# A change to a kernel

A Trainium2 kernel in Tile. Each change is traced through the code before it is run; then its result is given, and at the end why.

## The inputs

From the reference program:

~~~python
D_MODEL = 2048
BATCH = 1
SEQ = 256
DEPTH = 2
HEAD_DIM = 128
BLOCK = 128
WINDOW = 128
RMS_EPS = 1e-6
NEG_INF = -1e30
SWA_HEADS = 8
SWA_KV_HEADS = 2
SWA_WIDTH = SWA_HEADS * HEAD_DIM
SWA_KV_WIDTH = SWA_KV_HEADS * HEAD_DIM
MLA_HEADS = 4
MLA_NOPE_DIM = 128
MLA_ROPE_DIM = 64
MLA_V_DIM = 128
MLA_Q_RANK = 384
MLA_KV_RANK = 256
MLA_WIDTH = MLA_HEADS * MLA_V_DIM
ROPE_THETA = 10000.0
DIFF_HEADS = 4
DIFF_QK_DIM = 64
DIFF_V_DIM = 128
DIFF_QK_WIDTH = DIFF_HEADS * 2 * DIFF_QK_DIM
DIFF_WIDTH = DIFF_HEADS * DIFF_V_DIM
D_MIX = SWA_WIDTH + MLA_WIDTH + DIFF_WIDTH
SPLIT_SIZES = (SWA_WIDTH, SWA_KV_WIDTH, SWA_KV_WIDTH, SWA_WIDTH,
               MLA_Q_RANK, MLA_KV_RANK, MLA_ROPE_DIM, MLA_WIDTH,
               DIFF_QK_WIDTH, DIFF_QK_WIDTH, DIFF_WIDTH, DIFF_WIDTH)
SPLIT_OFFSETS = tuple(int(o) for o in np.cumsum(SPLIT_SIZES)[:-1])
D_IN = int(sum(SPLIT_SIZES))
kernel_name = "hymba_swa_mla_diff_encoder"
_drawn_inputs = setup_inputs
def setup_inputs(seed: int = 0) -> dict:
    key = jax.random.key(seed)
    ks = jax.random.split(key, 16)
    f32 = jnp.float32
    nrm = lambda k, shape, sc: jax.random.normal(k, shape, dtype=f32) * sc
    return {
        "x": nrm(ks[0], (BATCH, SEQ, D_MODEL), 1.0),
        "positions": jnp.arange(SEQ, dtype=jnp.int32),
        "norm_g": 1.0 + nrm(ks[1], (DEPTH, D_MODEL), 0.02),
        "w_in": nrm(ks[2], (DEPTH, D_MODEL, D_IN), D_MODEL ** -0.5),
        "swa_sink": nrm(ks[3], (DEPTH, SWA_HEADS), 0.5),
        "mla_q_norm": 1.0 + nrm(ks[4], (DEPTH, MLA_Q_RANK), 0.02),
        "mla_w_uq": nrm(ks[5], (DEPTH, MLA_Q_RANK, MLA_HEADS * (MLA_NOPE_DIM + MLA_ROPE_DIM)), MLA_Q_RANK ** -0.5),
        "mla_kv_norm": 1.0 + nrm(ks[6], (DEPTH, MLA_KV_RANK), 0.02),
        "mla_w_ukv": nrm(ks[7], (DEPTH, MLA_KV_RANK, MLA_HEADS * (MLA_NOPE_DIM + MLA_V_DIM)), MLA_KV_RANK ** -0.5),
        "diff_lambda": nrm(ks[8], (DEPTH, 4, DIFF_QK_DIM), 0.1),
        "diff_subln": 1.0 + nrm(ks[9], (DEPTH, DIFF_V_DIM), 0.02),
        "w_out": nrm(ks[10], (DEPTH, D_MIX, D_MODEL), D_MIX ** -0.5),
        "final_norm": 1.0 + nrm(ks[11], (D_MODEL,), 0.02),
    }
def setup_inputs(seed=0):
    import zlib
    import numpy as np
    out = dict(_drawn_inputs(seed))
    spreads = {}
    factors = {'norm_g': 3.994,
     'swa_sink': 64.0,
     'mla_q_norm': 8.0,
     'mla_kv_norm': 8.0,
     'diff_lambda': 3.736,
     'diff_subln': 8.0,
     'final_norm': 8.455}
    for name, (base, spread) in spreads.items():
        noise = np.random.default_rng([zlib.crc32(name.encode()), seed]).standard_normal(out[name].shape)
        drawn = base * np.exp(spread * noise) if base else spread * noise
        out[name] = __import__('jax').numpy.asarray(drawn.astype(out[name].dtype))
    for name, factor in factors.items():
        out[name] = (out[name] * factor).astype(out[name].dtype)
    return out
~~~

## The kernel

This version passes the check below. Parts that the changes do not touch are left out, as marked.

~~~python
# ... lines 1 to 6 stand in the diff
from concourse import mybir
from concourse._compat import with_exitstack
from concourse.masks import make_identity
F32 = mybir.dt.float32
F32R = mybir.dt.float32r
I32 = mybir.dt.int32
AF = mybir.ActivationFunctionType
ALU = mybir.AluOpType
AX = mybir.AxisListType
P = 128
D = 2048
S = 256
NT = S // P
DEPTH = 2
NK = D // P
# ... lines 22 to 24 left out
QR, KVR, RD, ND = 384, 256, 64, 128
AQ, AK, AV, AG, BL, BG, CQ, CK, CV, CG = 0, 1024, 1280, 1536, 2560, 3264, 3776, 4288, 4800, 5312
# ... lines 27 to 35 left out
def turn_parts():
# ... lines 37 to 39 left out
    for n in range(5):
        at = bits - 2 - 12 * (n + 1)
# ... lines 42 to 45 left out
def trunk(ctx, tc, x, positions, norm_g, w_in, swa_sink, mla_q_norm, mla_w_uq, mla_kv_norm, mla_w_ukv,
          diff_lambda, diff_subln, w_out, final_norm, rope_inv, out):
    nc = tc.nc
    ctx.enter_context(nc.allow_non_contiguous_dma(reason="small vectors"))
    pool = lambda name, bufs=1, **kw: ctx.enter_context(tc.tile_pool(name=name, bufs=bufs, **kw))
    const = pool("const")
    keep = pool("keep")
    wts = pool("wts")
    work = pool("work")
# ... lines 55 to 87 stand in the diff
    n_loaded = [0]
    n_split = [0]
    def load(n):
        p = pieces[n]
        p["raw"] = wts.tile([P] + p["shape"], F32, tag="raw", bufs=4, name=f"raw{n}")
        nc.sync.dma_start(p["raw"], p["src"])
    def split(n):
        p = pieces[n]
        p["hi"] = wts.tile([P] + p["shape"], F32R, tag="whi", bufs=3, name=f"whi{n}")
        p["lo"] = wts.tile([P] + p["shape"], F32R, tag="wlo", bufs=3, name=f"wlo{n}")
        raw = p.pop("raw")
        nc.scalar.activation(p["hi"], raw, AF.Copy)
        nc.vector.tensor_tensor(p["lo"], raw, p["hi"].bitcast(F32), ALU.subtract)
    def halves(hi, lo, src, sub_src=None):
# ... lines 102 to 110 stand in the diff
    gsub = const.tile([P, DEPTH], F32, name="gsub")
    lam = const.tile([P, DEPTH], F32, name="lam")
# ... lines 113 to 119 stand in the diff
        ang = work.tile([P, NT, H], F32, tag="y32", bufs=1, name="ang")
        for t in range(NT):
            nc.vector.tensor_scalar(ang[:, t, :], inv, pf[:, t:t + 1], None, ALU.mult)
        ah = small.tile([P, NT, H], F32R, tag="ah", bufs=1, name="ah")
        al = small.tile([P, NT, H], F32, tag="al", bufs=1, name="al")
# ... lines 125 to 132 stand in the diff
        MAGIC = 1.5 * 2.0 ** 23
        nc.vector.tensor_scalar(whole, prod, MAGIC, MAGIC, ALU.add, ALU.subtract)
        nc.vector.tensor_tensor(prod, prod, whole, ALU.subtract)
        turn = small.tile([P, 2, NT * H], F32, tag="turn", bufs=1, name="turn")
        nc.vector.tensor_reduce(turn[:, 1, :], prod.rearrange("p n f -> p f n"), AX.X, ALU.add)
        nc.vector.tensor_scalar(whole[:, 0, :], turn[:, 1, :], MAGIC, MAGIC, ALU.add, ALU.subtract)
        nc.vector.tensor_tensor(turn[:, 1, :], turn[:, 1, :], whole[:, 0, :], ALU.subtract)
        nc.vector.tensor_scalar(turn[:, 0, :], turn[:, 1, :], 0.25, None, ALU.add)
        nc.vector.tensor_scalar(whole[:, 1, :], turn[:, 0, :], MAGIC, MAGIC, ALU.add, ALU.subtract)
# ... lines 142 to 149 stand in the diff
                ti = work.tile([P, w], I32, tag="qf", bufs=2, name=f"pi{nm}{part}")
                nc.vector.tensor_scalar(ti, src, arg, None, op)
                tf = (small if w == NT else work).tile([P, w], F32, tag=f"pf{nm}{part}" if w == NT else "kf", bufs=1 if w == NT else 2, name=f"pf{nm}{part}")
                nc.vector.tensor_copy(tf, ti)
                sp[nm + part] = tf
        for t in range(NT):
            dl = work.tile([P, S], F32, tag="qf", bufs=2, name=f"dl{t}")
            nc.vector.tensor_scalar(dl, sp["rl"], sp["cl"][:, t:t + 1], None, ALU.subtract)
            nc.vector.tensor_scalar(dist[:, t, :], sp["rh"], sp["ch"][:, t:t + 1], 65536.0, ALU.subtract, ALU.mult)
            nc.vector.tensor_tensor(dist[:, t, :], dist[:, t, :], dl, ALU.add)
# ... lines 160 to 165 stand in the diff
        nc.vector.tensor_reduce(ls, pr, AX.X, ALU.add)
# ... lines 167 to 180 stand in the diff
        nc.vector.tensor_scalar(t, t, -0.5, 1.5, ALU.mult, ALU.add)
        nc.vector.tensor_tensor(r, y, t, ALU.mult)
        return r
    class Layer:
        pass
    def mm3(ps, lhi, llo, rhi, rlo, first, last):
        nc.tensor.matmul(ps, lhi, rhi, start=first, stop=False)
        nc.tensor.matmul(ps, lhi, rlo, start=False, stop=False)
# ... lines 189 to 229 stand in the diff
            nc.vector.tensor_copy(rb, L.r[:, t:t + 1].broadcast_to([P, P]))
            nc.tensor.transpose(ps[:, t * P:(t + 1) * P], rb, ident)
        L.R = keep.tile([P, S], F32, tag="R", name=f"R{L.l}")
        nc.scalar.copy(L.R, ps)
    def proj_a(L, w, c0, n, nkt, evac):
        st = {}
        step = nkt
        for k0 in range(0, NK, step):
            def use(p, k0=k0):
                if k0 == 0:
                    st["ps"] = [acc.tile([P, 512], F32, tag="acc", name=f"pa{L.l}_{c0}_{t}") for t in range(NT)]
                for t in range(NT):
                    for kk in range(step):
                        k = k0 + kk
                        hi, lo = L.h[k]
                        mm3(st["ps"][t][:, :n], hi[:, t * P:(t + 1) * P], lo[:, t * P:(t + 1) * P],
                            p["hi"][:, kk, :], p["lo"][:, kk, :], k == 0, k == NK - 1)
                if k0 + step == NK:
                    for t in range(NT):
                        evac(t, st["ps"][t][:, :n])
            piece(w[k0 * P:(k0 + step) * P, c0:c0 + n].rearrange("(k p) c -> p k c", p=P), [step, n], use)
    def proj_t(L, w, c0, evac):
        st = {}
        for k0 in range(0, NK, 4):
            def use(p, k0=k0):
                if k0 == 0:
                    st["ps"] = [acc.tile([P, 512], F32, tag="acc", name=f"pt{L.l}_{c0}_{f}") for f in range(2)]
                for f in range(2):
                    for kk in range(4):
                        k = k0 + kk
                        hi, lo = L.h[k]
                        fs = slice(f * P, (f + 1) * P)
                        mm3(st["ps"][f][:, :S], p["hi"][:, kk, fs], p["lo"][:, kk, fs], hi, lo, k == 0, k == NK - 1)
                    if k0 + 4 == NK:
                        evac(f, st["ps"][f][:, :S])
            piece(w[k0 * P:(k0 + 4) * P, c0:c0 + 2 * P].rearrange("(k p) c -> p k c", p=P), [4, 2 * P], use)
    def evac_qk(L, dst, i, ps, scale, tag):
        f = work.tile([P, S], F32, tag=tag + "f", bufs=2, name=f"{tag}f{L.l}_{i}")
        nc.vector.scalar_tensor_tensor(f, ps, scale, L.R, ALU.mult, ALU.mult)
        hi = work.tile([P, S], F32R, tag=tag + "h", bufs=4, name=f"{tag}h{L.l}_{i}")
        lo = work.tile([P, S], F32R, tag=tag + "l", bufs=4, name=f"{tag}l{L.l}_{i}")
        halves(hi, lo, f)
        dst[i] = (hi, lo)
    def evac_gate(L, dst, i, ps):
        g = work.tile([P, S], F32, tag="gate", bufs=4, name=f"g{L.l}_{i}")
# ... lines 275 to 287 stand in the diff
        if scaled:
            nc.vector.scalar_tensor_tensor(dst[1][:, t, :n], ps, r, dst[0][:, t, :n].bitcast(F32), ALU.mult, ALU.subtract)
        else:
            nc.vector.tensor_tensor(dst[1][:, t, :n], ps, dst[0][:, t, :n].bitcast(F32), ALU.subtract)
    def softmax(S_ps, sb, w, name):
        src = sb if S_ps is None else S_ps
        nm = small.tile([P, NT], F32, tag="nm", name=f"nm{name}")
        sm = small.tile([P, NT], F32, tag="sm", name=f"sm{name}")
# ... lines 296 to 301 left out
    def transpose_p(sb, name):
        ps = att.tile([P, NT, S], F32, tag="att", name=f"PT{name}")
        for kt in range(NT):
            for t in range(NT):
                nc.tensor.transpose(ps[:, kt, t * P:(t + 1) * P], sb[:, t, kt * P:(kt + 1) * P], ident)
        hi = work.tile([P, NT, S], F32R, tag="pth", bufs=2, name=f"pth{name}")
        lo = work.tile([P, NT, S], F32R, tag="ptl", bufs=2, name=f"ptl{name}")
        halves(hi, lo, ps)
        return hi, lo
    def pv(pt, v, d0, name):
        o = att.tile([P, S], F32, tag="att", name=f"O{name}")
        for kt in range(NT):
            mm3(o, v[0][:, kt, d0:d0 + P], v[1][:, kt, d0:d0 + P], pt[0][:, kt, :], pt[1][:, kt, :], kt == 0, kt == NT - 1)
        return o
    def put_y(L, e, o, gate):
        y = work.tile([P, S], F32, tag="y32", bufs=1, name=f"y{L.l}_{e}")
        nc.vector.tensor_tensor(y, o, gate, ALU.mult)
        hi = keep.tile([P, S], F32R, tag=f"yhi{e}", name=f"yhi{L.l}_{e}")
        lo = keep.tile([P, S], F32R, tag=f"ylo{e}", name=f"ylo{L.l}_{e}")
# ... lines 321 to 327 stand in the diff
        def scores():
            ps = att.tile([P, NT, S], F32, tag="att", name=f"S{name}")
            (qh, ql), (kh, kl) = L.qa.pop(h), L.ka[h // (A_HEADS // A_KV)]
            for t in range(NT):
                ts = slice(t * P, (t + 1) * P)
                mm3(ps[:, t, :], qh[:, ts], ql[:, ts], kh, kl, True, True)
            sb = work.tile([P, NT, S + 1], F32, tag="sb", bufs=3, name=f"sb{name}")
            nc.vector.scalar_tensor_tensor(sb[:, :, :S], dist_a, -(2.0 ** -(h + 1)), ps, ALU.mult, ALU.add)
# ... lines 336 to 349 left out
    def head_b(L, h):
        name = f"B{L.l}_{h}"
        st = {}
        def scores():
            ps = att.tile([P, NT, S], F32, tag="att", name=f"S{name}")
            (qh, ql), (kh, kl) = L.qb.pop(h), L.kb.pop(h)
            rs = slice((h % 2) * RD, (h % 2 + 1) * RD)
            for t in range(NT):
                ts = slice(t * P, (t + 1) * P)
                mm3(ps[:, t, :], qh[:, ts], ql[:, ts], kh, kl, True, False)
                mm3(ps[:, t, :], L.qr[0][rs, h // 2, ts], L.qr[1][rs, h // 2, ts], L.kr[0][rs, :], L.kr[1][rs, :], False, True)
            sb = work.tile([P, NT, S + 1], F32, tag="sb", bufs=3, name=f"sb{name}")
# ... lines 362 to 373 left out
    def head_c(L, h):
        name = f"C{L.l}_{h}"
        st = {}
        def scores():
            (qh, ql), (kh, kl) = L.qc.pop(h), L.kc.pop(h)
            sbs, rrs = [], []
            for c in range(2):
                ps = att.tile([P, NT, S], F32, tag="att", name=f"S{name}_{c}")
                rs = slice(c * 64, (c + 1) * 64)
                for t in range(NT):
                    ts = slice(t * P, (t + 1) * P)
                    mm3(ps[:, t, :], qh[rs, ts], ql[rs, ts], kh[rs, :], kl[rs, :], True, True)
                sb = work.tile([P, NT, S + 1], F32, tag="sb", bufs=3, name=f"sb{name}_{c}")
# ... lines 387 to 390 left out
            nc.vector.tensor_scalar(lr, rrs[1], lam[:, L.l:L.l + 1], None, ALU.mult)
            for t in range(NT):
                nc.vector.tensor_scalar(sbs[1][:, t, :S], sbs[1][:, t, :S], lr[:, t:t + 1], None, ALU.mult)
                nc.vector.scalar_tensor_tensor(sbs[0][:, t, :S], sbs[0][:, t, :S], rrs[0][:, t:t + 1], sbs[1][:, t, :S], ALU.mult, ALU.subtract)
            st["sb"] = sbs[0]
        def trans():
            st["pt"] = transpose_p(st["sb"], name)
        def out_():
# ... lines 399 to 404 stand in the diff
            nc.scalar.activation(rs, ps, AF.Ln, scale=1.0 / P, bias=eps)
            nc.scalar.activation(rs, rs, AF.Exp, scale=-0.5)
            g = L.gc.pop(h)
            nc.vector.scalar_tensor_tensor(rs, g, gsub[:, L.l:L.l + 1], rs, ALU.mult, ALU.mult)
            put_y(L, A_HEADS + B_HEADS + h, o, rs)
        scores()
# ... lines 411 to 436 stand in the diff
            nc.vector.scalar_tensor_tensor(L.cT[1][:, k, :], ps, gc, L.cT[0][:, k, :].bitcast(F32), ALU.mult, ALU.subtract)
    def rope(dst, src, t, heads, tmp, name):
        H = RD // 2
        co = cs[:, 0, t, :].unsqueeze(1).broadcast_to([P, heads, H])
        si = cs[:, 1, t, :].unsqueeze(1).broadcast_to([P, heads, H])
        x1, x2 = src[:, :, :H], src[:, :, H:]
        eng = nc.gpsimd
        eng.tensor_tensor(dst[:, :, :H], x1, co, ALU.mult)
        eng.tensor_tensor(tmp[:, :, :H], x2, si, ALU.mult)
        eng.tensor_tensor(dst[:, :, H:], x1, si, ALU.mult)
        eng.tensor_tensor(tmp[:, :, H:], x2, co, ALU.mult)
        eng.tensor_tensor(dst[:, :, :H], dst[:, :, :H], tmp[:, :, :H], ALU.subtract)
        eng.tensor_tensor(dst[:, :, H:], dst[:, :, H:], tmp[:, :, H:], ALU.add)
    def key_rope(L):
        kt = small.tile([P, NT, 2, RD], F32, tag="krt", bufs=1, name=f"krt{L.l}")
        tmp = small.tile([P, NT, 1, RD], F32, tag="krtmp", bufs=1, name=f"krtmp{L.l}")
# ... lines 453 to 458 stand in the diff
        L.kr = (work.tile([P, S], F32R, tag="krh", bufs=1, name=f"krh{L.l}"), work.tile([P, S], F32R, tag="krl", bufs=1, name=f"krl{L.l}"))
        halves(L.kr[0], L.kr[1], ps)
    def up_projections(L):
        l = L.l
        uq = mla_w_uq[l].rearrange("(k p) (h c) -> p k h c", p=P, c=ND + RD)
        ukv = mla_w_ukv[l].rearrange("(k p) (h c) -> p k h c", p=P, c=2 * P)
        sc = (ND + RD) ** -0.5
        def use_qr(p):
            qx = work.tile([P, NT, 4, RD], F32, tag="sb", bufs=3, name=f"qx{l}")
            qt = work.tile([P, NT, 4, RD], F32, tag="sb", bufs=3, name=f"qt{l}")
            for t in range(NT):
                ts = slice(t * P, (t + 1) * P)
                ps = acc.tile([P, 512], F32, tag="acc", name=f"pqr{l}_{t}")
# ... lines 472 to 477 left out
                ps = att.tile([P, 2, S], F32, tag="att", name=f"qrT{l}")
# ... lines 479 to 484 left out
        def use_kn(p):
            for h in range(B_HEADS):
                hs = slice(h * P, (h + 1) * P)
                ps = acc.tile([P, 512], F32, tag="acc", name=f"pkn{l}_{h}")
                for k in range(2):
                    mm3(ps[:, :S], p["hi"][:, k, hs], p["lo"][:, k, hs], L.cT[0][:, 3 + k, :], L.cT[1][:, 3 + k, :], k == 0, k == 1)
                hi = work.tile([P, S], F32R, tag="kh", bufs=4, name=f"kbh{l}_{h}")
# ... lines 492 to 498 left out
                ps = acc.tile([P, 512], F32, tag="acc", name=f"pvb{l}_{t}")
# ... lines 500 to 502 left out
        def use_qn(p, h0):
            for hh in range(2):
                hs = slice(hh * P, (hh + 1) * P)
                ps = acc.tile([P, 512], F32, tag="acc", name=f"pqn{l}_{h0 + hh}")
                for k in range(3):
                    mm3(ps[:, :S], p["hi"][:, k, hs], p["lo"][:, k, hs], L.cT[0][:, k, :], L.cT[1][:, k, :], k == 0, k == 2)
                f = work.tile([P, S], F32, tag="qf", bufs=2, name=f"qbf{l}_{h0 + hh}")
                nc.vector.tensor_scalar(f, ps[:, :S], sc, None, ALU.mult)
                hi = work.tile([P, S], F32R, tag="qh", bufs=4, name=f"qbh{l}_{h0 + hh}")
                lo = work.tile([P, S], F32R, tag="ql", bufs=4, name=f"qbl{l}_{h0 + hh}")
# ... lines 513 to 522 left out
        pieces.append(dict(srcs=srcs, shape=shape, use=use, heads=heads))
    def load_any(n):
        p = pieces[n]
        if "src" in p:
            return load(n)
        raw = p["raw"] = wts.tile([P] + p["shape"], F32, tag="raw", bufs=4, name=f"raw{n}")
        for src, k in p["srcs"]:
            nc.sync.dma_start(raw[:, k, :].rearrange("p (h c) -> p h c", h=p["heads"]), src)
    def task_piece(fn):
        pieces.append(dict(task=fn))
    layers = []
    for l in range(DEPTH):
# ... lines 535 to 586 stand in the diff
        for p in range(2):
            proj_t(L, w, CQ + 256 * p, lambda f, ps, p=p: evac_qk(L, L.qc, 2 * p + f, ps, 64 ** -0.5, "q"))
            proj_t(L, w, CK + 256 * p, lambda f, ps, p=p: evac_qk(L, L.kc, 2 * p + f, ps, 1.0, "k"))
            proj_t(L, w, CG + 256 * p, lambda f, ps, p=p: evac_gate(L, L.gc, 2 * p + f, ps))
            task_piece(lambda p=p: (later(0, lambda: head_c(L, 2 * p)), later(3, lambda: head_c(L, 2 * p + 1))))
        proj_t(L, w, AK, lambda f, ps: evac_qk(L, L.ka, f, ps, 1.0, "k"))
# ... lines 593 to 597 left out
        for p in range(4):
            proj_t(L, w, AQ + 256 * p, lambda f, ps, p=p: evac_qk(L, L.qa, 2 * p + f, ps, P ** -0.5, "q"))
            proj_t(L, w, AG + 256 * p, lambda f, ps, p=p: evac_gate(L, L.ga, 2 * p + f, ps))
            task_piece(lambda p=p: (later(0, lambda: head_a(L, 2 * p)), later(1, lambda: head_a(L, 2 * p + 1))))
        for j in range(4):
            out_chunk(L, j)
    for L in layers:
        build(L)
# ... lines 606 to 629 stand in the diff
            continue
        ahead(i + 1)
        p["use"](p)
        p.clear()
        i += 1
        clock[0] += 1
        run_tasks()
# ... lines 637 to 652 stand in the diff
    import concourse.bacc as bacc
    from concourse.bass_utils import run_bass_kernel_spmd
    nc = bacc.Bacc("TRN2", target_bir_lowering=False, num_devices=1)
    given = {name: np.ascontiguousarray(inputs[name]) for name in _INS}
    given["rope_inv"] = ROPE_INV.reshape(1, -1)
    arrays, args = {}, []
    for name, a in given.items():
        arrays[f"in_{name}"] = a
        args.append(nc.dram_tensor(f"in_{name}", a.shape, mybir.dt.from_np(a.dtype), kind="ExternalInput").ap())
    args.append(nc.dram_tensor("out", (1, S, D), F32, kind="ExternalOutput").ap())
# ... lines 663 to 666 left out
~~~

## The check

Each version is built for the chip and then run in the instruction-level simulator with its race detector on. The run must end, and the outputs must be finite and agree with the reference within bounds. A version can fail by a data race, a semaphore race, a deadlock, NaN or inf, wrong values, a read of memory that it has not written, or a refusal by the build. The simulator fills memory that was never written with NaN and refuses most reads of bytes that still belong to an earlier tile. Tile gives a tile its slot at its first write; tiles of one tag take their slots in the order in which the code first writes them, while other ready work may be reordered; a deadlock over slots is found when the kernel is built.

## Change 1, to the kernel above

~~~diff
--- before.py
+++ after.py
@@ -1,6 +1,6 @@
 import math
 from collections import deque
-from contextlib import ExitStack
+from contextlib import ExitStack, contextmanager
 import numpy as np
 import concourse.bass as bass
 import concourse.tile as tile
@@ -55,33 +55,59 @@
     small = pool("small", 4)
     acc = pool("acc", 4, space=bass.MemoryType.PSUM)
     att = pool("att", 4, space=bass.MemoryType.PSUM)
-    xc = []
-    for j in range(4):
-        t = keep.tile([P, NT, 512], F32, tag=f"x{j}", name=f"x{j}")
-        nc.scalar.dma_start(t, x[0, :, j * 512:(j + 1) * 512].rearrange("(t p) c -> p t c", p=P))
-        xc.append(t)
-    vecs = const.tile([44, P], F32, name="vecs")
-    nc.gpsimd.dma_start(vecs[0:32], norm_g.rearrange("l (k p) -> (l k) p", p=P))
-    nc.gpsimd.dma_start(vecs[32:38], mla_q_norm.rearrange("l (k p) -> (l k) p", p=P))
-    nc.gpsimd.dma_start(vecs[38:42], mla_kv_norm.rearrange("l (k p) -> (l k) p", p=P))
-    nc.gpsimd.dma_start(vecs[42:44], diff_subln)
+    @contextmanager
+    def in_order(*engines, chain=False):
+        engines = engines or (nc.tensor,)
+        kinds = [e.engine for e in engines]
+        traced = nc.cur_bb.bb.instructions
+        n = len(traced)
+        yield
+        for kind in kinds:
+            prev = next((i for i in reversed(traced[:n]) if i.engine == kind), None)
+            for i in traced[n:]:
+                if i.engine != kind:
+                    continue
+                if prev is not None:
+                    tc.add_manual_dep(i, prev.name, mybir.DependencyInfo(
+                        mybir.DependencyClass.NoSync, mybir.DependencyReason.DATA), reason="in_order")
+                prev = i
+                if not chain:
+                    break
+    nc.scalar.preload_act_table_set("natural_log_exp_and_others")
     ident = const.tile([P, P], F32, name="ident")
     make_identity(nc, ident)
+    warm = att.tile([P, 512], F32, tag="att", name="warm")
+    def warm_up(n):
+        for _ in range(n):
+            nc.tensor.transpose(warm[:, :P], ident, ident)
+    warm_up(8)
+    vec_x = work.tile([32, P], F32, tag="pth", bufs=2, name="vec_x")
+    nc.sync.dma_start(vec_x, norm_g.rearrange("l (k p) -> (l k) p", p=P))
+    xc = [keep.tile([P, NT, 512], F32, tag=f"x{j}", name=f"x{j}") for j in range(4)]
+    def load_x(j, parts=1):
+        w = 512 // parts
+        for n in range(parts):
+            c = j * 512 + n * w
+            nc.sync.dma_start(xc[j][:, :, n * w:(n + 1) * w], x[0, :, c:c + w].rearrange("(t p) c -> p t c", p=P))
     ones = const.tile([P, P], F32, name="ones")
     nc.gpsimd.memset(ones, 1.0)
     eps = const.tile([P, 1], F32, name="eps")
     nc.gpsimd.memset(eps, EPS)
-    prow = const.tile([P, S], I32, name="prow")
-    nc.gpsimd.dma_start(prow, positions.unsqueeze(0).partition_broadcast(P).rearrange("p a s -> p (a s)"))
+    vecs = work.tile([12, P], F32, tag="ptl", bufs=2, name="vecs")
+    nc.gpsimd.dma_start(vecs[0:6], mla_q_norm.rearrange("l (k p) -> (l k) p", p=P))
+    nc.gpsimd.dma_start(vecs[6:10], mla_kv_norm.rearrange("l (k p) -> (l k) p", p=P))
+    nc.gpsimd.dma_start(vecs[10:12], diff_subln)
     pcol = const.tile([P, NT], I32, name="pcol")
     nc.gpsimd.dma_start(pcol, positions.rearrange("(t p) -> p t", p=P))
-    inv = const.tile([P, RD // 2], F32, name="inv")
+    inv = work.tile([P, RD // 2], F32, tag="gate", bufs=4, name="inv")
     nc.gpsimd.dma_start(inv, rope_inv.partition_broadcast(P).rearrange("p a s -> p (a s)"))
+    prow = work.tile([P, S], I32, tag="gate", bufs=4, name="prow")
+    nc.gpsimd.dma_start(prow, positions.unsqueeze(0).partition_broadcast(P).rearrange("p a s -> p (a s)"))
+    lamp = work.tile([P, DEPTH, 2, 2, 64], F32, tag="pth", bufs=2, name="lamp")
+    nc.gpsimd.dma_start(lamp.rearrange("p l a b d -> p (l a b d)"),
+                        diff_lambda.rearrange("l a d -> (l a d)").unsqueeze(0).partition_broadcast(P).rearrange("p a s -> p (a s)"))
     sink = const.tile([P, DEPTH * A_HEADS], F32, name="sink")
     nc.gpsimd.dma_start(sink, swa_sink.rearrange("l h -> (l h)").unsqueeze(0).partition_broadcast(P).rearrange("p a s -> p (a s)"))
-    lamp = work.tile([P, DEPTH, 2, 2, 64], F32, tag="qf", bufs=2, name="lamp")
-    nc.gpsimd.dma_start(lamp.rearrange("p l a b d -> p (l a b d)"),
-                        diff_lambda.rearrange("l a d -> (l a d)").unsqueeze(0).partition_broadcast(P).rearrange("p a s -> p (a s)"))
     pieces = []
     def piece(src, shape, use):
         pieces.append(dict(src=src, shape=shape, use=use))
@@ -102,9 +128,15 @@
         nc.scalar.activation(hi, src, AF.Copy)
         nc.vector.tensor_tensor(lo, src, hi.bitcast(F32), ALU.subtract)
     gcol = const.tile([P, 44], F32, name="gcol")
-    pt = att.tile([P, 512], F32, tag="att", name="pt_vecs")
-    nc.tensor.transpose(pt[:, :44], vecs, ident[:44, :44])
-    nc.vector.tensor_copy(gcol, pt[:, :44])
+    def columns(v, at):
+        n = v.shape[0]
+        pt = att.tile([P, 512], F32, tag="att", name=f"pt_vecs{at}")
+        nc.tensor.transpose(pt[:, :n], v, ident[:n, :n])
+        nc.vector.tensor_copy(gcol[:, at:at + n], pt[:, :n])
+    def other_columns():
+        columns(vecs, 32)
+        for l in range(DEPTH):
+            nc.vector.tensor_scalar(gsub[:, l:l + 1], gcol[:, G_SUB + l:G_SUB + l + 1], 1.0 - lam_init(l), None, ALU.mult)
     G_NORM, G_Q, G_KV, G_SUB = 0, 32, 38, 42
     def lam_init(l):
         return 0.8 - 0.6 * math.exp(-0.3 * l)
@@ -113,7 +145,7 @@
     cs = const.tile([P, 2, NT, RD // 2], F32, name="cs")
     dist = const.tile([P, NT, S], F32, name="dist")
     dist_a = const.tile([P, NT, S], F32, name="dist_a")
-    def small_constants():
+    def rope_constants():
         H = RD // 2
         pf = small.tile([P, NT], F32, tag="pf", bufs=1, name="pf")
         nc.vector.tensor_copy(pf, pcol)
@@ -125,8 +157,8 @@
         nc.vector.tensor_copy(ah, ang)
         nc.vector.tensor_tensor(al, ang, ah.bitcast(F32), ALU.subtract)
         parts = turn_parts()
-        prod = work.tile([P, 9, NT * H], F32, tag="big", bufs=5, name="prod")
-        whole = work.tile([P, 9, NT * H], F32, tag="big", bufs=5, name="whole")
+        prod = work.tile([P, 9, NT * H], F32, tag="cTh", bufs=1, name="prod")
+        whole = work.tile([P, 9, NT * H], F32, tag="cTl", bufs=1, name="whole")
         for n in range(9):
             a, c = (ah.bitcast(F32), parts[n]) if n < 5 else (al, parts[n - 5])
             nc.vector.tensor_scalar(prod[:, n, :], a.rearrange("p t h -> p (t h)"), c, None, ALU.mult)
@@ -142,8 +174,11 @@
         nc.vector.tensor_tensor(turn[:, 0, :], turn[:, 0, :], whole[:, 1, :], ALU.subtract)
         lim = 0.5 - 2.0 ** -24
         nc.vector.tensor_scalar(turn, turn, lim, -lim, ALU.min, ALU.max)
+        later(8, lambda: sines(turn), nc.scalar)
+    def sines(turn):
         nc.scalar.activation(cs.rearrange("p a t h -> p a (t h)"), turn, AF.Sin, scale=2.0 * math.pi)
-        nc.scalar.preload_act_table_set("natural_log_exp_and_others")
+        tc.keep_in_program_order(nc.scalar.preload_act_table_set("natural_log_exp_and_others"))
+    def distance_constants():
         sp = {}
         for nm, src, w in (("r", prow, S), ("c", pcol, NT)):
             for part, op, arg in (("h", ALU.arith_shift_right, 16), ("l", ALU.bitwise_and, 0xFFFF)):
@@ -160,6 +195,7 @@
         nc.vector.scalar_tensor_tensor(dist, dist, -1.0, dist, ALU.mult, ALU.max)
         nc.vector.tensor_scalar(dist_a, dist, float(P), BIG, ALU.is_gt, ALU.mult)
         nc.vector.tensor_tensor(dist_a, dist_a, dist, ALU.add)
+    def lambdas():
         pr = work.tile([P, DEPTH, 2, 64], F32, tag="kf", bufs=2, name="lam_pr")
         nc.vector.tensor_tensor(pr, lamp[:, :, :, 0, :], lamp[:, :, :, 1, :], ALU.mult)
         ls = small.tile([P, DEPTH, 2], F32, tag="ls", bufs=1, name="ls")
@@ -167,14 +203,13 @@
         nc.scalar.activation(ls, ls, AF.Exp)
         for l in range(DEPTH):
             nc.vector.tensor_scalar(lam[:, l:l + 1], ls[:, l, 0:1], ls[:, l, 1:2], lam_init(l), ALU.subtract, ALU.add)
-            nc.vector.tensor_scalar(gsub[:, l:l + 1], gcol[:, G_SUB + l:G_SUB + l + 1], 1.0 - lam_init(l), None, ALU.mult)
     def rsqrt(ss, n, w, name):
         v = small.tile([P, w], F32, tag=f"rs_v{w}", name=f"{name}_v")
         y = small.tile([P, w], F32, tag=f"rs_y{w}", name=f"{name}_y")
         t = small.tile([P, w], F32, tag=f"rs_t{w}", name=f"{name}_t")
         r = small.tile([P, w], F32, tag=f"rs_r{w}", name=f"{name}_r")
+        nc.scalar.activation(y, ss, AF.Ln, scale=1.0 / n, bias=eps)
         nc.vector.tensor_scalar(v, ss, 1.0 / n, EPS, ALU.mult, ALU.add)
-        nc.scalar.activation(y, v, AF.Ln)
         nc.scalar.activation(y, y, AF.Exp, scale=-0.5)
         nc.vector.tensor_tensor(t, y, y, ALU.mult)
         nc.vector.tensor_tensor(t, t, v, ALU.mult)
@@ -189,41 +224,45 @@
         nc.tensor.matmul(ps, llo, rhi, start=False, stop=last)
     tasks = deque()
     clock = [0]
-    def later(n, fn):
-        tasks.append((clock[0] + n, fn))
+    def later(n, fn, *engines):
+        tasks.append((clock[0] + n, fn, engines))
     def run_tasks():
         for _ in range(len(tasks)):
-            at, fn = tasks.popleft()
+            at, fn, engines = tasks.popleft()
             if at <= clock[0]:
-                fn()
+                with in_order(nc.tensor, *engines):
+                    fn()
             else:
-                tasks.append((at, fn))
+                tasks.append((at, fn, engines))
     def x_stats(L, j):
-        if j == 0:
+        if not hasattr(L, "ss"):
             L.ss = small.tile([P, NT, 4], F32, tag="ss_x", bufs=2, name=f"ss{L.l}")
         for t in range(NT):
             junk = work.tile([P, 512], F32, tag="sb", bufs=3, name=f"sqx{L.l}_{j}_{t}")
             nc.scalar.activation(junk, xc[j][:, t, :], AF.Square, accum_out=L.ss[:, t, j:j + 1])
-    def x_transpose(L, j):
-        for kp in range(2):
-            ps = att.tile([P, 2, S], F32, tag="att", name=f"xT{L.l}_{j}_{kp}")
-            hi = keep.tile([P, 2, S], F32R, tag=f"hhi{2 * j + kp}", name=f"hhi{L.l}_{j}_{kp}")
-            lo = keep.tile([P, 2, S], F32R, tag=f"hlo{2 * j + kp}", name=f"hlo{L.l}_{j}_{kp}")
-            for a in range(2):
-                c = (kp * 2 + a) * P
-                for t in range(NT):
-                    nc.tensor.transpose(ps[:, a, t * P:(t + 1) * P], xc[j][:, t, c:c + P], ident)
+    def x_transpose(L, j, kps=(0, 1)):
+        for kp in kps:
+            pss = []
             for a in range(2):
                 k = 4 * j + 2 * kp + a
+                c = (kp * 2 + a) * P
+                ps = att.tile([P, S], F32, tag="att", name=f"xT{L.l}_{k}")
+                for t in range(NT):
+                    nc.tensor.transpose(ps[:, t * P:(t + 1) * P], xc[j][:, t, c:c + P], ident)
+                pss.append(ps)
+            for a in range(2):
+                k = 4 * j + 2 * kp + a
+                hi = keep.tile([P, S], F32R, tag=f"hhi{k}", name=f"hhi{L.l}_{k}")
+                lo = keep.tile([P, S], F32R, tag=f"hlo{k}", name=f"hlo{L.l}_{k}")
                 g = gcol[:, G_NORM + L.l * NK + k:G_NORM + L.l * NK + k + 1]
-                nc.scalar.activation(hi[:, a, :], ps[:, a, :], AF.Copy, scale=g)
-                nc.vector.scalar_tensor_tensor(lo[:, a, :], ps[:, a, :], g, hi[:, a, :].bitcast(F32), ALU.mult, ALU.subtract)
-            for a in range(2):
-                L.h[4 * j + 2 * kp + a] = (hi[:, a, :], lo[:, a, :])
+                nc.scalar.activation(hi, pss[a], AF.Copy, scale=g)
+                nc.vector.scalar_tensor_tensor(lo, pss[a], g, hi.bitcast(F32), ALU.mult, ALU.subtract)
+                L.h[k] = (hi, lo)
     def x_scale(L):
         tot = small.tile([P, NT], F32, tag="ss_t", name=f"sst{L.l}")
         nc.vector.tensor_reduce(tot, L.ss, AX.X, ALU.add)
         L.r = rsqrt(tot, D, NT, f"rx{L.l}")
+    def x_scale_row(L):
         ps = att.tile([P, S], F32, tag="att", name=f"rT{L.l}")
         for t in range(NT):
             rb = work.tile([P, P], F32, tag="kf", bufs=2, name=f"rb{L.l}_{t}")
@@ -275,13 +314,13 @@
         e = work.tile([P, S], F32, tag="ge", bufs=2, name=f"ge{L.l}_{i}")
         nc.vector.tensor_tensor(g, ps, L.R, ALU.mult)
         nc.scalar.activation(e, g, AF.Exp, scale=-1.0)
-        nc.scalar.activation(e, e, AF.Identity, bias=1.0)
-        nc.vector.reciprocal(e, e)
+        nc.scalar.activation(e, e, AF.Ln, bias=1.0)
+        nc.scalar.activation(e, e, AF.Exp, scale=-1.0)
         nc.gpsimd.tensor_tensor(g, g, e, ALU.mult)
         dst[i] = g
     def v_tiles(name):
-        return (work.tile([P, NT, 512], F32R, tag="big", bufs=5, name=name + "h"),
-                work.tile([P, NT, 512], F32R, tag="big", bufs=5, name=name + "l"))
+        return (work.tile([P, NT, 512], F32R, tag="v", bufs=4, name=name + "h"),
+                work.tile([P, NT, 512], F32R, tag="v", bufs=4, name=name + "l"))
     def evac_v(L, dst, t, ps, n, scaled):
         r = L.r[:, t:t + 1] if scaled else 1.0
         nc.scalar.activation(dst[0][:, t, :n], ps, AF.Copy, scale=r)
@@ -321,7 +360,7 @@
         nc.scalar.activation(hi, y, AF.Copy)
         nc.vector.tensor_tensor(lo, y, hi.bitcast(F32), ALU.subtract)
         L.y[e] = (hi, lo)
-    LAG_T, LAG_V = 2, 4
+    LAG_T, LAG_V = 3, 5
     def head_a(L, h):
         name = f"A{L.l}_{h}"
         st = {}
@@ -399,6 +438,8 @@
             o = pv(st["pt"], L.vc, h * P, name)
             sq = work.tile([P, S], F32, tag="ge", bufs=2, name=f"sq{name}")
             nc.scalar.activation(sq, o, AF.Square)
+            later(1, lambda: norm(o, sq))
+        def norm(o, sq):
             ps = att.tile([P, S], F32, tag="att", name=f"ss{name}")
             nc.tensor.matmul(ps, ones, sq, start=True, stop=True)
             rs = work.tile([P, S], F32, tag="ge", bufs=2, name=f"rs{name}")
@@ -411,26 +452,27 @@
         later(LAG_T, trans)
         later(LAG_V, out_)
     def evac_latent(L, which, t, ps):
-        if not hasattr(L, "cn"):
-            L.cn = work.tile([P, NT, QR + KVR], F32, tag="big", bufs=5, name=f"cn{L.l}")
-            L.krow = small.tile([P, NT, RD], F32, tag="krow", bufs=1, name=f"krow{L.l}")
-            L.cT = (work.tile([P, 5, S], F32R, tag="big", bufs=5, name=f"cTh{L.l}"),
-                    work.tile([P, 5, S], F32R, tag="big", bufs=5, name=f"cTl{L.l}"))
-        n, o0 = (QR, 0) if which == 0 else (KVR, QR)
+        n = QR if which == 0 else KVR
+        cn = L.cn[which, t] = work.tile([P, n], F32, tag=("pth", "ptl")[t], bufs=2, name=f"cn{L.l}_{which}_{t}")
         r = L.r[:, t:t + 1]
         ss = small.tile([P, 1], F32, tag="ss_l", name=f"ssl{L.l}_{which}_{t}")
-        nc.scalar.activation(L.cn[:, t, o0:o0 + n], ps[:, :n], AF.Square, scale=r, accum_out=ss)
+        nc.scalar.activation(cn, ps[:, :n], AF.Square, scale=r, accum_out=ss)
         rn = rsqrt(ss, n, 1, f"rl{L.l}_{which}_{t}")
         nc.vector.tensor_tensor(rn, rn, r, ALU.mult)
-        nc.vector.tensor_scalar(L.cn[:, t, o0:o0 + n], ps[:, :n], rn, None, ALU.mult)
+        nc.vector.tensor_scalar(cn, ps[:, :n], rn, None, ALU.mult)
         if which == 1:
+            if t == 0:
+                L.krow = small.tile([P, NT, RD], F32, tag="krow", bufs=1, name=f"krow{L.l}")
             nc.vector.tensor_scalar(L.krow[:, t, :], ps[:, KVR:KVR + RD], r, None, ALU.mult)
     def latent_transpose(L, which):
+        if which == 0:
+            L.cT = tuple(work.tile([P, 5, S], F32R, tag="cT" + n, bufs=1, name=f"cT{n}{L.l}") for n in "hl")
         ks = range(3) if which == 0 else range(3, 5)
         for k in ks:
+            c = (k - ks[0]) * P
             ps = att.tile([P, S], F32, tag="att", name=f"cT{L.l}_{k}")
             for t in range(NT):
-                nc.tensor.transpose(ps[:, t * P:(t + 1) * P], L.cn[:, t, k * P:(k + 1) * P], ident)
+                nc.tensor.transpose(ps[:, t * P:(t + 1) * P], L.cn[which, t][:, c:c + P], ident)
             g = G_Q + L.l * 3 + k if which == 0 else G_KV + L.l * 2 + k - 3
             gc = gcol[:, g:g + 1]
             nc.scalar.activation(L.cT[0][:, k, :], ps, AF.Copy, scale=gc)
@@ -453,6 +495,8 @@
         for t in range(NT):
             rope(kt[:, t, 0:1, :], L.krow[:, t:t + 1, :], t, 1, tmp[:, t], f"kr{L.l}")
         nc.gpsimd.tensor_copy(kt[:, :, 1, :], kt[:, :, 0, :])
+        later(5, lambda: key_transpose(L, kt))
+    def key_transpose(L, kt):
         ps = att.tile([P, S], F32, tag="att", name=f"krT{L.l}")
         for t in range(NT):
             nc.tensor.transpose(ps[:, t * P:(t + 1) * P], kt[:, t].rearrange("p a d -> p (a d)"), ident)
@@ -535,52 +579,99 @@
         L = Layer()
         L.l, L.h, L.y = l, {}, {}
         L.qa, L.ga, L.qb, L.kb, L.gb, L.qc, L.kc, L.gc = ({} for _ in range(8))
-        L.ka = {}
+        L.ka, L.cn = {}, {}
         layers.append(L)
     yorder = [8, 9, 10, 11, 12, 13, 14, 15, 0, 1, 2, 3, 4, 5, 6, 7]
     def out_chunk(L, j):
-        st = {}
+        st = {"held": []}
         w = w_out[L.l]
-        for n, e0 in enumerate(range(0, NK, 2)):
-            def use(p, n=n, e0=e0):
+        final = L.l + 1 == DEPTH
+        HOLD = 3 if final and j == 3 else 0
+        def products(p, n, t):
+            ts = slice(t * P, (t + 1) * P)
+            for i in range(2):
+                e = 2 * n + i
+                hi, lo = L.y[yorder[e]]
+                mm3(st["ps"][t], hi[:, ts], lo[:, ts], p["hi"][:, i, :], p["lo"][:, i, :], e == 0, e == NK - 1)
+        def add(t):
+            if final:
+                final_add(L, j, t, st["ps"][t])
+            else:
+                nc.vector.tensor_tensor(xc[j][:, t, :], xc[j][:, t, :], st["ps"][t], ALU.add)
+        for n in range(NK // 2):
+            def use(p, n=n):
                 if n == 0:
                     st["ps"] = [acc.tile([P, 512], F32, tag="acc", name=f"po{L.l}_{j}_{t}") for t in range(NT)]
-                for t in range(NT):
-                    ts = slice(t * P, (t + 1) * P)
-                    for i in range(2):
-                        hi, lo = L.y[yorder[e0 + i]]
-                        mm3(st["ps"][t], hi[:, ts], lo[:, ts], p["hi"][:, i, :], p["lo"][:, i, :], e0 + i == 0, e0 + i == NK - 1)
-                if e0 + 2 == NK:
-                    for t in range(NT):
-                        nc.vector.tensor_tensor(xc[j][:, t, :], xc[j][:, t, :], st["ps"][t], ALU.add)
-                    if L.l + 1 < DEPTH:
+                last = n == NK // 2 - 1
+                if final and j == 0 and last:
+                    load_final(L)
+                products(p, n, 0)
+                if n >= NK // 2 - HOLD:
+                    st["held"].append((dict(p), n))
+                else:
+                    products(p, n, 1)
+                if last:
+                    add(0)
+                    for q, m in st["held"]:
+                        products(q, m, 1)
+                    add(1)
+                    if not final:
                         N = layers[L.l + 1]
                         x_stats(N, j)
                         later(1, lambda: x_transpose(N, j))
                         if j == 3:
                             later(2, lambda: x_scale(N))
-                    else:
-                        if j == 0:
-                            L.fss = small.tile([P, NT, 4], F32, tag="ss_x", bufs=2, name="ssf")
-                        for t in range(NT):
-                            junk = work.tile([P, 512], F32, tag="sb", bufs=3, name=f"sqf_{j}_{t}")
-                            nc.scalar.activation(junk, xc[j][:, t, :], AF.Square, accum_out=L.fss[:, t, j:j + 1])
-            r0 = yorder[e0] * P
+                            later(8, lambda: x_scale_row(N))
+            r0 = yorder[2 * n] * P
             piece(w[r0:r0 + 2 * P, j * 512:(j + 1) * 512].rearrange("(k p) c -> p k c", p=P), [2, 512], use)
+    def load_final(L):
+        L.fss = small.tile([P, NT, 5], F32, tag="fss", bufs=1, name="fss")
+        L.gf = []
+        for j in range(4):
+            gf = work.tile([P, 512], F32, tag=("pth", "ptl")[j % 2], bufs=2, name=f"gf{j}")
+            nc.gpsimd.dma_start(gf, final_norm[j * 512:(j + 1) * 512].unsqueeze(0).partition_broadcast(P).rearrange("p a c -> p (a c)"))
+            L.gf.append(gf)
+    def final_add(L, j, t, ps):
+        xt = xc[j][:, t, :]
+        for c, at in ((slice(0, 512), j),) if j < 3 else ((slice(0, 256), 3), (slice(256, 512), 4)):
+            nc.vector.tensor_tensor(xt[:, c], xt[:, c], ps[:, c], ALU.add)
+            junk = work.tile([P, 512], F32, tag="sb", bufs=3, name=f"sqf_{at}_{t}")
+            nc.scalar.activation(junk[:, c], xt[:, c], AF.Square, accum_out=L.fss[:, t, at:at + 1])
+        if j < 3:
+            nc.gpsimd.tensor_tensor(xt, xt, L.gf[j], ALU.mult)
+            return
+        tot = small.tile([P, 1], F32, tag="ss_l", name=f"sstf{t}")
+        nc.vector.tensor_reduce(tot, L.fss[:, t, :], AX.X, ALU.add)
+        r = rsqrt(tot, D, 1, f"rf{t}")
+        for n in (3, 1, 0, 2):
+            xt = xc[n][:, t, :]
+            if n == 3:
+                nc.vector.scalar_tensor_tensor(xt, xt, r, L.gf[3], ALU.mult, ALU.mult)
+            elif n == 0:
+                nc.vector.tensor_scalar(xt, xt, r, None, ALU.mult)
+            else:
+                nc.scalar.activation(xt, xt, AF.Copy, scale=r)
+            (nc.scalar if n == 2 else nc.sync).dma_start(out[0, t * P:(t + 1) * P, n * 512:(n + 1) * 512], xt)
     def build(L):
         l = L.l
         w = w_in[l]
-        proj_a(L, w, BL, QR, 2, lambda t, ps: evac_latent(L, 0, t, ps))
-        task_piece(lambda: later(2, lambda: latent_transpose(L, 0)))
-        proj_a(L, w, BL + QR, KVR + RD, 2, lambda t, ps: evac_latent(L, 1, t, ps))
-        task_piece(lambda: (later(1, lambda: key_rope(L)), later(2, lambda: latent_transpose(L, 1))))
+        lag = 5 if l == 0 else 1
+        proj_a(L, w, BL, QR, 2, lambda t, ps: later(lag, lambda: evac_latent(L, 0, t, ps)))
+        task_piece(lambda: later(lag + 5, lambda: latent_transpose(L, 0)))
+        proj_a(L, w, BL + QR, KVR + RD, 2, lambda t, ps: later(1, lambda: evac_latent(L, 1, t, ps)))
+        task_piece(lambda: (later(4, lambda: key_rope(L)), later(6, lambda: latent_transpose(L, 1))))
         def vc(t, ps):
             if t == 0:
                 L.vc = v_tiles(f"vc{l}")
             evac_v(L, L.vc, t, ps, 512, True)
         proj_a(L, w, CV, 512, 2, vc)
+        n = len(pieces)
         up_projections(L)
+        ups = pieces[n:]
+        del pieces[n:]
         proj_t(L, w, BG, lambda f, ps: evac_gate(L, L.gb, f, ps))
+        gates = pieces[n:]
+        pieces[n:] = ups[:3] + [gates[0], ups[3], gates[1], ups[4]] + gates[2:]
         task_piece(lambda: (later(0, lambda: head_b(L, 0)), later(2, lambda: head_b(L, 1))))
         proj_t(L, w, BG + 256, lambda f, ps: evac_gate(L, L.gb, 2 + f, ps))
         task_piece(lambda: (later(0, lambda: head_b(L, 2)), later(2, lambda: head_b(L, 3))))
@@ -606,24 +697,48 @@
     real = [n for n, p in enumerate(pieces) if "task" not in p]
     LOADS, SPLITS = 4, 2
     nl = ns = 0
-    def ahead(i):
+    def ahead(i, splits=SPLITS):
         nonlocal nl, ns
         while nl < min(len(real), i + LOADS):
             load_any(real[nl])
             nl += 1
-        while ns < min(len(real), i + SPLITS):
+        while ns < min(len(real), i + splits):
             split(real[ns])
             ns += 1
     L0 = layers[0]
-    ahead(0)
     for j in range(4):
-        x_transpose(L0, j)
+        load_x(j, 2 if j == 0 else 1)
+        while nl < min(len(real), 2 * (j + 1), LOADS):
+            load_any(real[nl])
+            nl += 1
     for j in range(4):
-        x_stats(L0, j)
-    small_constants()
-    x_scale(L0)
+        later(8 + j, lambda j=j: x_stats(L0, j), nc.scalar)
+    later(12, lambda: x_scale(L0), nc.vector, nc.scalar)
+    later(15, lambda: x_scale_row(L0))
+    later(9, rope_constants, nc.vector)
+    later(9, other_columns, nc.vector)
+    later(26, distance_constants, nc.vector)
     i = 0
-    for p in pieces:
+    with in_order(nc.tensor, nc.vector, nc.scalar, chain=True):
+        columns(vec_x, 0)
+        warm_up(2)
+        x_transpose(L0, 0, [0])
+        warm_up(8)
+        ahead(0, 1)
+        x_transpose(L0, 0, [1])
+        ahead(0, 2)
+        while i < 8:
+            if i < 6:
+                x_transpose(L0, (i + 2) // 2, [i % 2])
+            ahead(i, 3)
+            if i == 5:
+                lambdas()
+            p = pieces[i]
+            p["use"](p)
+            p.clear()
+            i += 1
+            clock[0] += 1
+    for p in pieces[i:]:
         if "task" in p:
             p["task"]()
             run_tasks()
@@ -637,16 +752,6 @@
     while tasks:
         clock[0] += 1
         run_tasks()
-    L = layers[-1]
-    tot = small.tile([P, NT], F32, tag="ss_t", name="sstf")
-    nc.vector.tensor_reduce(tot, L.fss, AX.X, ALU.add)
-    r = rsqrt(tot, D, NT, "rf")
-    for j in range(4):
-        gf = wts.tile([P, 512], F32, tag="raw", bufs=4, name=f"gf{j}")
-        nc.sync.dma_start(gf, final_norm[j * 512:(j + 1) * 512].unsqueeze(0).partition_broadcast(P).rearrange("p a c -> p (a c)"))
-        for t in range(NT):
-            nc.vector.scalar_tensor_tensor(xc[j][:, t, :], xc[j][:, t, :], r[:, t:t + 1], gf, ALU.mult, ALU.mult)
-        nc.sync.dma_start(out[0, :, j * 512:(j + 1) * 512].rearrange("(t p) c -> p t c", p=P), xc[j])
 _INS = ["x", "positions", "norm_g", "w_in", "swa_sink", "mla_q_norm", "mla_w_uq", "mla_kv_norm", "mla_w_ukv",
         "diff_lambda", "diff_subln", "w_out", "final_norm"]
 def kernel(**inputs):
~~~

### Trace

1. The hunks in order.
   - Imports gain `contextmanager`.
   - The prologue gains `in_order`, an early table preload, a `warm` tile in PSUM `att`, and `vec_x` (tag pth). It also gains `vecs` of 12 rows (ptl), `inv` and `prow` (gate), and `lamp` (pth). x loads move to the sync queue.
   - `columns`/`other_columns` fill `gcol`. The constants split into four functions, with prod/whole in cTh/cTl.
   - `rsqrt` and the gate change arithmetic. Tasks carry engines. `hhi`/`hlo` become 16 tags.
   - V tiles go to tag v (4 bufs), cn to pth/ptl, and LAG becomes 3, 5. `norm` and `key_transpose` are delayed.
   - `out_chunk` holds three pieces, and the final norm is merged in.
   - `build` delays evacuations and reorders pieces. The driver runs eight pieces under a chained order.

2. Who writes `gcol`? `columns(vec_x, 0)` writes columns 0:32 from the 32 rows of norm_g. `columns(vecs, 32)` writes 32:44, rows 0:6, 6:10 and 10:12 matching G_Q 32, G_KV 38 and G_SUB 42. The latter runs at clock 9, ahead of its readers: the `gsub` scaling right after it in `other_columns`, and `latent_transpose(L, 0)` at 18. x_transpose reads only 0:32. `gsub` is written at 9, long before head_c. Every column has its writer first.

3. First eight pieces: is `L.h[k]` filled? Piece i reads k = 2i and 2i+1. Before the loop k 0..3 exist. Trip i=0 makes `(0+2)//2`=1, kp 0: k 4, 5. Trip i=3 makes j=2, kp 1: k 10, 11. Trip i=5 makes j=3, kp 1: k 14, 15, read by piece 7. All precede.

4. Weight slots there. `ahead(i, 3)` splits through piece i+2, so whi/wlo hold i, i+1, i+2: three of three. Piece i+2 takes the slot of i-1, whose matmuls are earlier in the code. Raw i+3 takes the slot of raw i-1, already split. The main loop's `ahead(i + 1)` with two splits reaches i+2 as well.

5. Could the chained edges form a cycle with slots? They run from each PE, DVE or ACT instruction to the previous one on its engine, always backward in program order. A cycle would need a slot released only later in the code. In att, `warm` holds one until the second `warm_up(8)`, pt_vecs0 one, and the first two xT tiles two: four. pt_vecs0 ends at its copy. The next two xT tiles come after the first pair's hi/lo reads. Inputs arrive on sync and gpsimd queues, and all x loads precede raw4. No cycle.

6. Deferred evacuation on acc, layer 0. BL fills clocks 0..7 and holds two acc tiles; its evac is at 7+5=12. BL+QR allocates two at clock 8: four of four. Its evac is at 15+1=16, run after the clock-15 piece and before CV allocates at 16; BL's pair is free since 12. `evac_latent` at 12 needs `L.r`: `x_scale` is also at 12 but was queued first, and `run_tasks` preserves queue order. x_stats ran at 8..11, giving all four columns of L.ss.

7. Tags pth/ptl. vec_x and lamp are last read in the prologue (`columns`, and `lambdas` at i=5), vecs at 9. cn 0,0 and 0,1 come at 12 and end at 18; cn 1,0 and 1,1 come at 16 and end at 22. That is two per tag. In layer 1 the times are V+8 and V+16, with transposes at V+14 and V+22, and no head is active.

8. RoPE and cT. prod/whole are used at 9; cT is first written at 18 in the same single-buffer tags, after their last reads. `sines` runs at 17, key_rope at 16+4=20, key_transpose at 25, up-projections from 24, and the first head_b at 33. krow is written at 16. `x_scale_row` is at 15 and the first gate evac at 32. `distance_constants` at 26 reads prow before the gates need all four slots at 36.

9. Reordered pieces: ups are qr, kn, v, qn0, qn2. gate[0] takes two acc tiles held to gate[3], while each use_qn takes two and reads them at once. Would a strict rotation block the second use_qn on the gate's slots? Slots come from a free pool, so the first pair's slots serve. The question closes.

10. Longer lags. Tag sb (3): head_b scores at 33, 35, 37, 39 and trans at 36, 38, 40, 42, so at most two are live. head_c at T and T+3: trans of the first is queued before the second's scores, and even otherwise 1+2=3. `sq` in ge waits one clock; outs are at T+5 and T+8, so only one sq is held and rs or a gate's e has the other slot. `o` holds one att slot for that clock, leaving three for tiles that release in program order. The v tag needs vc and vb (4); va comes after head_b's last out at 44.

11. Are y tiles ready for out_chunk 0? With the last A task at T, head 6 finishes at T+5 and head 7 at T+1+5=T+6. Pieces use y[6] and y[7] at T+7, after `run_tasks` at T+6. y[12..15] are older despite `norm`.

12. Final chunk. `n >= 5` holds pieces 5, 6, 7: three whi/wlo slots, and no piece follows to ask for a fourth. `dict(p)` survives `p.clear()`. For t=1, e runs 0..9 inline and 10..15 from held, so start and stop are correct. fss is written at 0..2, then 3 and 4, before its reduce. gf takes two slots in each of pth and ptl at T+7, after transpose_p users end at T+6. Columns j<3 get gf on GpSimd in SBUF, then r; j=3 gets both. Every output block is stored after its scaling.

13. Arithmetic. exp(-ln(1+e^-g)) equals 1/(1+e^-g). Gate inputs have a spread near 4, so e^-g is far from overflow. All inputs to Ln are positive. In rsqrt `bias=eps` equals the old v. ScalarE's Ln and Exp share the natural_log_exp set per the Trainium skill's ScalarE activation page.

14. Space: big was 5×5120=25600 B; v 16384 plus cT 10240 is 26624, +1024. prow, inv and vecs leave const, −1664. Net it does not grow. PSUM stays 4+4 banks.

15. Layer-1 order: x_transpose of chunk 3 at U+1 precedes piece 6, which needs k 12. x_scale at U+2 precedes the evac at U+9. x_scale_row at U+8 precedes the gates.

16. Forecast: no fault emerges. The riskiest new access is the held pieces' t=1 products, closed by `n >= NK // 2 - HOLD` matching three buffers. Leftover doubt is `keep_in_program_order` and the handling of manual edges by the builder, which the printed lines do not show. A pass is expected.

Verdict before the run: it passes the check (chance of passing: 82 in 100).

### Result

The version passed the check.

## Why change 1 passed

A near version deadlocked:

~~~text
DeadlockException: Deadlock detected!
Tile pthA1_6_9031 (needed by I-9033, InstActivation from kernel.py::125) is waiting for a slot of tag 'pth' of pool 'work' (bufs=2); all of that tag's slots are held by gf0_8951, gf2_8955.
Tile whi271_9298 (needed by I-9300, InstActivation from kernel.py::122) is waiting for a slot of tag 'whi' of pool 'wts' (bufs=3); all of that tag's slots are held by whi261_9095, whi269_9262, whi270_9280.
Tile po1_2_0_9328 (needed by I-9330, InstMatmult from kernel.py::213) is waiting for a slot of tag 'acc' of pool 'acc' (bufs=4); all of that tag's slots are held by po1_0_0_8948, po1_0_1_8949, po1_1_0_9174, po1_1_1_9175.
[cut]
~~~

From that version to this one (the hunks that bear on the fault; 15 others are left out):

~~~diff
--- before.py
+++ after.py
@@ -589,7 +603,7 @@
                 if n == 0:
                     st["ps"] = [acc.tile([P, 512], F32, tag="acc", name=f"po{L.l}_{j}_{t}") for t in range(NT)]
-                    if final and j == 0:
-                        load_final(L)
                 last = n == NK // 2 - 1
+                if final and j == 0 and last:
+                    load_final(L)
                 products(p, n, 0)
                 if n >= NK // 2 - HOLD:
~~~

The easiest place to break is the life of the `gf` tiles, which share `pth` and `ptl` (bufs=2) with `transpose_p`. With the last head_a task at clock T, head 6 transposes at T+3 and head 7 at T+4. Their `pv` reads come at T+5 and T+6. `if final and j == 0 and last:` calls `load_final` in the piece at T+7, after all of them. gf0 and gf2 then take the two `pth` slots, and no later head needs one.

The near version called `load_final` under `if n == 0`, at T. Its message says so: `pthA1_6_9031` waits while the slots are held by `gf0_8951, gf2_8955`, ids right after `po1_0_0_8948` and `po1_0_1_8949`. gf0 is freed only by its multiply in `final_add`. That follows the chunk's last products, which read `L.y[6]`, and y 6 needs `pthA1_6`. This closes the cycle. The waits on `whi271_9298` and `po1_2_0_9328` are likely the queue behind it.

The deciding rule comes from the check: a tile takes its slot at its first write, and tiles of one tag are first written in code order. The message names the holders. The build found the deadlock, so no program existed. Behaviour on a chip is not run.

The trace in hindsight. Step 12 decided it: "gf takes two slots in each of pth and ptl at T+7, after transpose_p users end at T+6". Recounted, T+3 and T+4 for the transposes and T+5 and T+6 for the reads hold. The last step called the held products the riskiest access, while the near run broke at the `gf` slots; step 12 had closed both. The pass settles for the build and simulator the open doubt over `keep_in_program_order` and the manual edges. Step 9's order of the up-projection pieces rested partly on left-out lines.

To carry over. When a load issued ahead of its use borrows a tag from tiles still to be written, check that every such tile is first written and last read before the load. Where one is first written after the load while such loads hold all of the tag's slots, the reader of at least one of those loads must not depend on it.
